# A change to a kernel

A Trainium2 kernel in raw Bass. Each change is traced through the code before it is run; then its result is given, and at the end why.

## The inputs

From the reference program:

~~~python
D_MODEL = 1024
BATCH = 1
SEQ = 256
DEPTH = 2
N_MIXERS = 2
N_A = (DEPTH + 1) // 2
N_B = DEPTH // 2
EPS = 1e-6
A_HEADS = 4
A_DQK = D_MODEL // 8
A_DV = D_MODEL // 4
A_CHUNK = 64
A_TOK = 2 * A_HEADS * A_DQK + 2 * A_HEADS * A_DV + 2 * A_HEADS
B_HEADS = 16
B_KV_HEADS = 2
B_GROUP = B_HEADS // B_KV_HEADS
B_HD = D_MODEL // 16
B_WINDOW = 128
B_BLOCK = 128
B_TOK = (B_HEADS + 2 * B_KV_HEADS) * B_HD
ROT_DIM = B_HD // 4
ROPE_THETA = 500000.0
N_MEM = 256
M_HEADS = 4
M_HD = D_MODEL // 8
M_Q = M_HEADS * M_HD
A_IN = A_TOK + M_Q
B_IN = B_TOK + M_Q
A_OUT = A_HEADS * A_DV + M_Q
B_OUT = B_HEADS * B_HD + M_Q
D_FF = 256 * ((8 * D_MODEL // 3 + 255) // 256)
DEPTH_2 = 1
CHUNK = 64
SSD_EXPAND = 2
SSD_INNER = SSD_EXPAND * D_MODEL
SSD_HEAD_DIM = 64
SSD_HEADS = SSD_INNER // SSD_HEAD_DIM
SSD_GROUPS = 4
SSD_HPG = SSD_HEADS // SSD_GROUPS
SSD_STATE = 128
SSD_CONV = 4
SSD_XBC = SSD_INNER + 2 * SSD_GROUPS * SSD_STATE
SCONV_DIM = D_MODEL
SCONV_K = 3
def setup_inputs(seed=0):
    out = dict(first_inputs(seed))
    for name, value in second_inputs(seed + 1).items():
        if name != "x":
            out[name + "_2"] = value
    return out
def setup_inputs(seed=0):
    import zlib
    import numpy as np
    out = dict(_drawn_inputs(seed))
    spreads = {}
    factors = {'mem_norm_g': 8.0,
     'ffn2_norm_g': 2.892,
     'xa_q_norm_g': 8.0,
     'xa_k_norm_g': 8.0,
     'a_h_norm_g': 3.782,
     'b_q_norm_g': 8.0,
     'b_k_norm_g': 8.0,
     'b_sinks': 200.0,
     'ssd_conv_b_2': 30.692,
     'norm_mix_w_2': 3.495,
     'd_skip_2': 57.0,
     'ssd_norm_w_2': 41.845,
     'norm_ffn_w_2': 5.353}
    for name, (base, spread) in spreads.items():
        noise = np.random.default_rng([zlib.crc32(name.encode()), seed]).standard_normal(out[name].shape)
        drawn = base * np.exp(spread * noise) if base else spread * noise
        out[name] = __import__('jax').numpy.asarray(drawn.astype(out[name].dtype))
    for name, factor in factors.items():
        out[name] = (out[name] * factor).astype(out[name].dtype)
    return out
~~~

## The kernel

This version passes the check below. Parts that the changes do not touch are left out, as marked.

~~~python
from contextlib import ExitStack
import concourse.bass as bass
import numpy as np
from concourse import mybir
F32 = mybir.dt.float32
F32R = mybir.dt.float32r
I32 = mybir.dt.int32
ALU = mybir.AluOpType
ACT = mybir.ActivationFunctionType
AXX = mybir.AxisListType.X
P = 128
T = 256
# ... lines 13 to 34 left out
    def at(self, step):
        return self.known[step] if self.known else 1
# ... lines 37 to 58 left out
    add("aproj", "d" * 8)
    add("sconv", "ggg" * 4)
    add("sproj", "dddd")
    add("w_o", "dddd")
    add("ffn4", ffn)
    return first, opens
def build(nc, a, out, known=None):
    U, OPENS = plan_units()
    NU = len(OPENS)
    fills = [sum(OPENS[v] for v in range(u + 1) if v % RING == u % RING) for u in range(NU)]
    counts = {e: Count((known or {}).get(e)) for e in ("vec", "act", "pe", "pool", "root")}
    vec, act_, pe_, pool_, root_ = (counts[e] for e in ("vec", "act", "pe", "pool", "root"))
    with ExitStack() as ctx:
        def sb(name, shape, dt=F32):
            return ctx.enter_context(nc.sbuf_tensor(name, shape, dt))
        def sem(name):
            return ctx.enter_context(nc.semaphore(name))
        w_raw = sb("w_raw", [P, RING, UNIT])
        w_hi = sb("w_hi", [P, RING, UNIT], F32R)
        w_lo = sb("w_lo", [P, RING, UNIT], F32R)
        x = sb("x", [P, 2, D])
        xg_hi = sb("xg_hi", [P, DT, T], F32R)
        xg_lo = sb("xg_lo", [P, DT, T], F32R)
        y_hi = sb("y_hi", [P, 16, T], F32R)
        y_lo = sb("y_lo", [P, 16, T], F32R)
        rstd = sb("rstd", [P, T])
        r2 = sb("r2", [P, T])
        norms = sb("norms", [P, 12])
        ssq, rn_v, rn_y, rn_t, rcol = norms[:, 0:4], norms[:, 4:6], norms[:, 6:8], norms[:, 8:10], norms[:, 10:12]
        ident = sb("ident", [P, P])
# ... lines 89 to 99 stand in the diff
        sinks = sb("sinks", [P, 16])
        inv_freq = sb("inv_freq", [P, 1])
        gain_qk = sb("gain_qk", [P, 2])
        gain_b = sb("gain_b", [P, 2])
        rope = band[:, 384:896].rearrange("p (k t) -> p k t", t=T)
        small = sb("small", [P, 64])
        mem_k = sb("mem_k", [P, 4, T])
        mem_v = sb("mem_v", [P, 2, 512])
        scr = sb("scr", [P, 14336])
        ps = ctx.enter_context(nc.psum_tensor("ps", [P, 8, 512], F32))
        STAT = 7
        def KB(at, size):
            return scr[:, int(at * 256):int((at + size) * 256)]
        def tiles(ap, n=T):
            return ap.rearrange("p (k t) -> p k t", t=n)
        rows, early = tiles(KB(12, 1.5), P), KB(13.5, 0.5)[0:24]
        pos = KB(39, 1).bitcast(I32)
        sq_out = tiles(KB(0, 8), D)
        gate_s, h_s = tiles(KB(8, 2)), tiles(KB(10, 2))
        memin = tiles(KB(24, 8), D)
        fin_gain, x_gain, yout = KB(12, 4), tiles(KB(16, 8), D), tiles(KB(24, 8), D)
        w_landed = [sem(f"w_landed{s}") for s in range(RING)]
        w_rounded = sem("w_rounded")
        w_split = sem("w_split")
        w_used = sem("w_used")
        drained = [sem(f"drained{b}") for b in range(RING)]
        loaded = sem("loaded")
        gain_loaded = sem("gain_loaded")
        x_loaded, mem_loaded = sem("x_loaded"), [sem(f"mem_loaded{q}") for q in range(4)]
        piece_landed = {(u, j): sem(f"piece_landed{u}{j}") for u, n in ((0, 4), (1, 2)) for j in range(n)}
        stored = sem("stored")
        rows_stored = sem("rows_stored")
# ... lines 132 to 140 left out
        vec_done, act_done, pe_done, pool_done = (sem(n) for n in ("vec_done", "act_done", "pe_done", "pool_done"))
# ... lines 142 to 190 left out
        def col(name, k=0):
            tile, at = GAIN[name]
            return cols[:, tile, at + k:at + k + 1]
# ... lines 194 to 217 left out
            return (xg_hi, xg_lo) if n else (y_hi, y_lo)
        nth = {int(p[0][3:]): k for k, p in enumerate(q for q in PHASES if q[0].startswith("ffn"))}
        a_q, a_k = tiles(KB(0, 4)), tiles(KB(4, 4))
        a_vt, a_v = tiles(KB(8, 8)), tiles(KB(16, 8), D)
        a_e, a_s = tiles(KB(24, 6), 384), tiles(KB(30, 6), 384)
        a_o = tiles(KB(36, 8))
        a_rows = tiles(KB(48, 8))
        GI, GF, GL, LOGF, CUM, GU, GM, GE = range(8)
        a_rden = tiles(KB(0, 4))
        a_h = tiles(KB(8, 8))
        a_hsq = tiles(KB(16, 8))
        u_col = small[:, 0:8]
        xq_a, xsq_a, p_a, pt_a = tiles(KB(44, 4)), tiles(KB(4, 4)), tiles(KB(16, 8)), tiles(KB(0, 8))
        m_stat, m_sum, m_inv, m_r, m_v, m_t = (small[:, 8 * k:8 * k + 8] for k in range(1, 7))
        b_x = tiles(KB(0, 10))
        b_kx = KB(10, 1)
        b_v = tiles(KB(11, 1), P)
        b_sqk, b_rv, b_ry, b_rt = (KB(at, 1) for at in (12, 13, 14, 15))
        b_sq = tiles(KB(36, 8), 512)
        b_sq_tiles = tiles(KB(36, 8))
        b_rows = KB(20, 1)[0:16]
        b_rot = tiles(KB(16, 4), 512)
        b_s = tiles(KB(24, 12), 384)
        b_pt = tiles(KB(36, 6), 384)
        B_STEPS = [(8, 1)] + [(2 * j, 2) for j in range(4)]
        xq_b, xsq_b, p_b, pt_b = tiles(KB(24, 4)), tiles(KB(28, 4)), tiles(KB(44, 8)), tiles(KB(28, 8))
        b_stat = sb("b_stat", [P, 5, 16, 2])
        b_r = sb("b_r", [P, 2, 16])
        b_rvt = small[:, 0:64]
# ... lines 247 to 257 stand in the diff
        s_zsq = tiles(KB(40, 4))
        g_v, g_y, g_t = KB(48, 2), KB(50, 2), KB(52, 2)
        s_gate = {("ga", tt): KB(16 + 4 * tt, 4) for tt in range(2)}
        s_gate.update({("gb", tt): g.rearrange("p a b -> p (a b)") for tt, g in enumerate((s_in, s_cv))})
        s_br = tiles(KB(32, 4), 512)
        s_merged = tiles(KB(36, 8), D)
        r_half = sb("r_half", [P, 2])
        def gate_bank(g, tt):
            return (4 + (U["ga"] + tt) % RING) if g == 0 else (2, 4 + (U["ga"] + 2) % RING)[tt]
        A_BANK, B_BANK = ((0, 3), (1, 2)), ((4, 5), (6, 7))
        ssd_small = sb("ssd_small", [P, 274])
        dt_bias, a_log = ssd_small[0:32, 0:1], ssd_small[0:32, 1:2]
        d_col, d_all = ssd_small[:, 2:18], ssd_small[:, 18:50]
        dt_col = ssd_small[:, 50:114]
        bias_col = ssd_small[:, 114:210]
        rise_col = ssd_small[:, 210:274].rearrange("p (b h) -> p h b", b=2)
        uses = [(kind, 4 * b + h) for kind, b in (("S", 0), ("S", 1), ("T", 0), ("T", 1), ("S", 2), ("S", 3), ("T", 2), ("T", 3))
                for h in range(4)]
        BANK = {use: 4 + (U["mixb"] + 4 + k) % RING for k, use in enumerate(uses)}
        BEFORE = {use: uses[k - 3] for k, use in enumerate(uses) if k > 2}
        def rot_bank(j):
            return ps[:, 2 + j % 2, :] if j else ps[:, STAT, :]
# ... lines 280 to 291 stand in the diff
        STEP_AT = {c: j for j, c in enumerate((9, 11, 12, 13, 15, 16, 17, 18))}
        GATED_AT = {12: (0,), 14: (1,), 15: (2,), 17: (3,), 20: (4, 5), 21: (6, 7)}
        SQUARED_AT = {13: (0,), 15: (1,), 16: (2,), 18: (3,), 21: (4, 5), 22: (6, 7)}
        def conv_tile(c):
            return 16 + 2 * c if c < 4 else 2 * (c - 4)
        def bank(u):
            return 4 + u % RING
        def wide(ap, n=2):
            return ap.unsqueeze(1).broadcast_to([ap.shape[0], n, ap.shape[1]])
        A_rows = nc.dram_tensor("ssd_decay_rows", (32, T), F32).ap()
        block = ctx.enter_context(nc.Block())
        @block.sync
        def _(sp):
            def load(u, src, i=0, split_cols=False):
                if isinstance(i, int) and u + 6 * i >= NU:
                    return
                if u >= RING:
                    sp.wait_ge(w_split, u - RING + 1 + 6 * i)
                raw = w_raw[:, u % RING, :]
                width = UNIT // len(src)
                for j, part in enumerate(src):
                    if split_cols:
                        dst = raw.rearrange("p (k c) -> p k c", k=4)[:, :, 256 * j:256 * j + 256]
                    else:
                        dst = raw[:, width * j:width * j + width].rearrange("p (k c) -> p k c", k=part.shape[1])
                    sp.dma_start(dst, part).then_inc(piece_landed[u, j] if u < 2 else w_landed[u % RING], 16)
            def ffn(f):
                u = U[f"ffn{f}"]
                def gate_up(v, i, n=0):
                    for half in range(2):
# ... lines 322 to 328 left out
                if f == 4:
                    sp.dma_start(fin_gain, a["final_norm_w_2"].partition_broadcast(P)).then_inc(fin_loaded, 16)
                with sp.Fori(0, (NI - 3) // 2) as n:
# ... lines 332 to 336 left out
            def small_inputs():
                sp.wait_ge(pool_done, pool_.at("rows 0"))
                for at, ap, n, tile in vec_rows[2:]:
                    w = ap.shape[1]
                    for c in range(0, P, w):
                        sp.dma_start(rows[at:at + n, tile, c:c + w], ap).then_inc(loaded, 16)
                for j in range(2):
                    sp.dma_start(gate_bias[:, j:j + 1], a["a_gate_b"][0][4 * j:4 * j + 4].unsqueeze(1)).then_inc(loaded, 16)
                for dst, src in ((dt_bias, a["dt_bias_2"]), (a_log, a["a_log_2"])):
                    sp.dma_start(dst, src[0].unsqueeze(1)).then_inc(loaded, 16)
                for dst, src in ((sinks[:, :], a["b_sinks"]), (d_all, a["d_skip_2"]), (pos, a["positions"])):
                    sp.dma_start(dst, src[0].partition_broadcast(P)).then_inc(loaded, 16)
                sp.dma_start(inv_freq[:, :], a["inv_freq"]).then_inc(loaded, 16)
            def mem():
                load(U["mem"], g_pieces(a["mem_w_kv"], 0))
                for j in (1, 2):
                    load(U["mem"] + j, g_src(a["mem_w_kv"], 256 * j))
                sp.dma_start(x[:, :, :], a["x"][0].rearrange("(k p) d -> p k d", p=P)).then_inc(x_loaded, 16)
                load(U["mem"] + 3, g_src(a["mem_w_kv"], 768))
            def mixa():
                for j, c in enumerate([A_GATES] + [256 * k for k in range(12)][:4] + [D + 256 * k for k in range(4)]
                                      + [A_TOK, A_TOK + 256] + [2 * D + 256 * k for k in range(4)]):
                    load(U["mixa"] + j, g_src(a["a_w_in"][0], c))
                for j in range(6):
                    load(U["mixa_out"] + j, d_src(a["a_w_out"][0], 256 * j))
            def mixb():
                for j, c in enumerate([B_TOK, B_TOK + 256, D] + [256 * k for k in range(4)]):
                    load(U["mixb"] + j, g_src(a["b_w_in"][0], c))
                for j, k in enumerate((4, 5, 0, 1, 2, 3)):
                    load(U["mixb_out"] + j, d_src(a["b_w_out"][0], 256 * k))
            def ssd():
                w = a["w_in_2"][0]
                load(U["dt"], g_src(w, SSD_DT))
# ... lines 370 to 375 stand in the diff
                xbc = [SSD_XBC + 2048 + 256 * j for j in range(4)] + [SSD_XBC + 256 * j for j in range(4)]
                xz = [c + 256 * j for j in range(4) for c in (SSD_XBC + 1024, 0)]
                z = [1024 + 256 * j for j in range(4)]
                for c, at in enumerate(xbc + xz + z):
                    load(U["bc"] + c, g_src(w, at))
                    if c == 6:
                        sp.wait_ge(vec_done, vec.at("S A 1"))
                        sp.dma_start(A_rows, s_A).then_inc(rows_stored, 16)
                    if c in A_LOAD_AT:
                        decay_rows(A_LOAD_AT[c])
                for name, c in (("ga", SSD_GA), ("gb", SSD_GB)):
                    for j in range(4):
                        load(U[name] + j, row_src(w, 512 * (j % 2), c + 512 * (j // 2)))
                        if name == "ga" and 20 + j in A_LOAD_AT:
                            decay_rows(A_LOAD_AT[20 + j])
                for j in range(8):
                    load(U["aproj"] + j, row_src(a["w_ssd_proj_2"][0], 512 * (j % 4), 512 * (j // 4)))
                for j in range(4):
                    for k, c in enumerate((SSD_SC, SSD_SX, SSD_SB)):
                        load(U["sconv"] + 3 * j + k, g_src(w, c + 256 * j))
                for j in range(4):
                    load(U["sproj"] + j, row_src(a["w_sconv_proj_2"][0], 512 * (j % 2), 512 * (j // 2)))
                for j in range(4):
                    load(U["w_o"] + j, d_src(a["w_o_2"][0], 256 * j))
            for name, _, _ in PHASES:
                if name.startswith("ffn"):
                    ffn(int(name[3:]))
                elif name != "final":
                    {"mem": mem, "mixa": mixa, "mixb": mixb, "ssd": ssd}[name]()
            def store(tt, h):
                f = slice(512 * h, 512 * h + 512)
                sp.dma_start(out[0][tt * P:tt * P + P, f], yout[:, tt, f]).then_inc(stored, 16)
            sp.wait_ge(vec_done, vec.at("out 0 1"))
            store(0, 1)
            sp.wait_ge(act_done, act_.at("out 0 0"))
            store(0, 0)
            sp.wait_ge(vec_done, vec.at("out 1 1"))
            store(1, 1)
            sp.wait_ge(stored, 64)
        @block.gpsimd
        def _(pool):
            pool.memset(rows[:, :, :], 0.0).then_inc(pool_done, pool_("rows 0"))
            pool.memset(ones[:, :], 1.0).then_inc(pool_done, pool_("ones"))
            pool.memset(ident[:, :], 0.0).then_inc(pool_done, pool_("ident 0"))
            pool.wait_ge(pool_done, pool_.at("ident 0"))
            pool.affine_select(out=ident[:, :], in_=ident[:, :], compare_op=ALU.not_equal, fill=1.0, base=0,
                               pattern=[[-1, P]], channel_multiplier=1).then_inc(pool_done, pool_("ident"))
            def fill(dst, name, steps):
                pool.memset(dst, 0.0).then_inc(pool_done, pool_(name + " 0"))
# ... lines 425 to 434 left out
            fill(rotate[:, :], "rotate", [s for j in (0, B_HD) for s in (
                (rotate[:, j:j + 8], -1.0, -j - 8, [[-1, 8]], ALU.not_equal),
                (rotate[:, j + 8:j + 16], 1.0, -j, [[-1, 8]], ALU.not_equal))])
            fill(swap[:, :], "swap", [(swap[:, 0:64], 1.0, -64, [[-1, 64]], ALU.not_equal),
                                      (swap[:, 64:P], 1.0, 0, [[-1, 64]], ALU.not_equal)])
# ... lines 440 to 458 left out
            def weigh(j):
                for h in range(4 * j, 4 * j + 4):
                    pool.wait_ge(act_done, act_.at(f"S e {h} 2"))
                    pool.wait_ge(vec_done, vec.at(f"S CB {h // 8}"))
                    pool.tensor_tensor(e_slot(h), e_slot(h), s_cb[:, h // 8:h // 8 + 1], ALU.mult).then_inc(pool_done, pool_(f"S s {h}"))
            def ssd():
# ... lines 465 to 472 left out
                for c in range(24):
                    if c - 1 in STEP_AT:
                        weigh(STEP_AT[c - 1])
# ... lines 476 to 481 left out
        def _(act):
# ... lines 483 to 759 left out
            def ssd(n, gain):
# ... lines 761 to 781 left out
                def conv_silu(c):
# ... lines 783 to 785 left out
                    act.activation(s_x[:, t0:t0 + 2], s_cv[:, q:q + 2], ACT.Silu).then_inc(act_done, act_(f"S x {c}"))
# ... lines 787 to 790 left out
                def exps(j):
                    use("exp")
                    for h in range(4 * j, 4 * j + 4):
                        if h % 2 == 0:
                            act.wait_ge(vec_done, vec.at(f"S seg {h}"))
                            for i in (h, h + 1):
                                act.activation(e_slot(i)[:, 0, P:2 * P], a_slot(i)[:, 0, P:], ACT.Exp,
                                               bias=bias_col[:, 64 + i:65 + i]).then_inc(act_done, act_(f"S e {i} 1"))
                        for b in range(2):
                            e = e_slot(h)[:, 0, 2 * b * P:2 * b * P + P]
                            act.activation(e, e, ACT.Exp, bias=bias_col[:, 32 * b + h:32 * b + h + 1]).then_inc(act_done, act_(f"S e {h} {2 * b}"))
                for c in range(28):
# ... lines 803 to 805 left out
                    if c - 1 in STEP_AT and first:
                        exps(STEP_AT[c - 1])
# ... lines 808 to 813 left out
                    if c - 1 in STEP_AT and not first:
                        exps(STEP_AT[c - 1])
# ... lines 816 to 870 left out
            def z_square(i):
                act.wait_ge(vec_done, vec.at(f"S yz {i}"))
                act.activation(s_z[i], s_x[:, 2 * i:2 * i + 2], ACT.Square).then_inc(act_done, act_(f"S zsq {i}"))
            def high_tiles(ks):
                for k in ks:
                    act.wait_ge(vec_done, vec.at(f"S yn {k}"))
                    act.activation(y_hi[:, k], s_x[:, k], ACT.Copy).then_inc(act_done, act_(f"S hi {k}"))
# ... lines 878 to 917 left out
        def _(dve):
# ... lines 919 to 992 left out
            def evac(dst, u, i=0, scale=1.0, r=None):
                dve.wait_ge(w_used, u + 1 + 6 * i)
                dve.scalar_tensor_tensor(out=dst, in0=tiles(ps[:, bank(u), :]), scalar=scale, in1=wide(rstd[:, :] if r is None else r),
                                         op0=ALU.mult, op1=ALU.mult).then_inc(drained[u % RING], 1)
            def ffn(f, n, gain, factor):
# ... lines 998 to 1030 left out
                if f == 0:
                    next(extra)
                    dve.wait_ge(pe_done, pe_.at("vectors"))
                    dve.tensor_copy(cols[:, 0, N_EARLY:], ps[:, STAT, N_EARLY:P]).then_inc(vec_done, vec("cols 0"))
                    dve.tensor_copy(cols[:, 1:, :], ps[:, STAT, P:3 * P].rearrange("p (a b) -> p a b", a=2)).then_inc(vec_done, vec("cols"))
                    dve.wait_ge(vec_done, vec.at("cols"))
# ... lines 1037 to 1251 left out
                        dve.tensor_tensor(b_s[:, h % 8], ps[:, BANK["S", h], 0:384], window[:, :], ALU.add).then_inc(vec_done, vec(f"B s {h}"))
# ... lines 1253 to 1333 left out
            def ssd(n, gain, factor):
# ... lines 1335 to 1342 left out
                dve.wait_ge(vec_done, vec.at("S dt x"))
                dve.scalar_tensor_tensor(out=s_dtl, in0=s_dtx, scalar=-1.0, in1=s_dtx, op0=ALU.mult, op1=ALU.min).then_inc(vec_done, vec("S -abs"))
                for e in range(2):
                    dve.tensor_copy(d_col[64 * e:64 * e + 64], d_all[64 * e:64 * e + 64].rearrange("p (j e) -> p e j", e=2)[:, e]).then_inc(vec_done, vec(f"S d {e}"))
                dve.tensor_scalar(r_half[:, :], rcol, 0.5, None, ALU.mult).then_inc(vec_done, vec("S r half"))
                def dt_rows():
                    dve.wait_ge(act_done, act_.at("S softplus"))
                    dve.scalar_tensor_tensor(out=s_dt, in0=s_dtx, scalar=0.0, in1=s_dtl, op0=ALU.max, op1=ALU.add).then_inc(vec_done, vec("S dt"))
                    dve.wait_ge(vec_done, vec.at("S dt"))
                    dve.tensor_scalar(s_dA, s_dt, a_log, -1.0, ALU.mult, ALU.mult).then_inc(vec_done, vec("S dA"))
                    dve.wait_ge(vec_done, vec.at("S dA"))
                    for b in range(2):
                        blk = slice(b * P, b * P + P)
                        dve.tensor_tensor_scan(s_A[:, blk], ones[0:32, 0:1].broadcast_to([32, P]), s_dA[:, blk], 0.0, ALU.mult,
                                               ALU.add).then_inc(vec_done, vec(f"S A {b}"))
                    dve.wait_ge(vec_done, vec.at("S A 1"))
                    dve.tensor_scalar(s_nA, s_A, -1.0, None, ALU.mult).then_inc(vec_done, vec("S -A"))
                    dve.wait_ge(vec_done, vec.at("S -A"))
                    dve.tensor_scalar(s_cross[:, 0:P], s_nA[:, 0:P], s_A[:, P - 1:P], None, ALU.add).then_inc(vec_done, vec("S cross"))
                def taps(c, at):
                    q, k0 = 2 * (c % 2), U["bc"] + at
                    for tap_ in (2, 1, 0):
                        s = 3 - tap_
                        for t in range(2):
                            if tap_ == 2:
                                dve.wait_ge(act_done, act_.at(f"S tap {c} {t}"))
                                dve.wait_ge(drained[k0 % RING], fills[k0])
                            else:
                                dve.wait_ge(vec_done, vec.at(f"S tap{tap_ + 1} {c} {t}"))
                            dve.scalar_tensor_tensor(out=s_cv[:, q + t, s:], in0=s_in[:, q + t, 0:T - s], scalar=col(f"conv_w{tap_}", conv_tile(c) + t),
# ... lines 1373 to 1391 stand in the diff
                def skip(j):
                    for t in range(2):
                        k = 2 * j + t
                        dve.wait_ge(pe_done, pe_.at(f"S y {4 * j + 3}"))
                        dve.scalar_tensor_tensor(out=s_x[:, k], in0=s_x[:, k], scalar=d_col[:, k:k + 1], in1=ps[:, 2 + j % 2, t * T:t * T + T],
                                                 op0=ALU.mult, op1=ALU.add).then_inc(vec_done, vec(f"S y {k}"))
                def gate_z(i):
                    dve.wait_ge(act_done, act_.at(f"S z {i}"))
                    dve.wait_ge(vec_done, vec.at(f"S y {2 * i + 1}"))
                    dve.tensor_tensor(s_x[:, 2 * i:2 * i + 2], s_x[:, 2 * i:2 * i + 2], s_z[i], ALU.mult).then_inc(vec_done, vec(f"S yz {i}"))
                def group_root(i):
                    dve.wait_ge(pe_done, pe_.at(f"S zsum {4 * i + 3}"))
                    root(g_y, ps[:, STAT if i == 0 else 1, :], g_v, g_y, g_t, 1.0 / 512)
                def normed(ks):
                    for k in ks:
                        dve.scalar_tensor_tensor(out=s_x[:, k], in0=s_x[:, k], scalar=col("ssd_norm", k), in1=tiles(g_y)[:, k // 4 % 2],
                                                 op0=ALU.mult, op1=ALU.mult).then_inc(vec_done, vec(f"S yn {k}"))
                def lows(ks):
                    for k in ks:
                        dve.wait_ge(act_done, act_.at(f"S hi {k}"))
                        dve.tensor_tensor(y_lo[:, k], s_x[:, k], y_hi[:, k].bitcast(F32), ALU.subtract).then_inc(vec_done, vec(f"S lo {k}"))
                for c in range(28):
                    if c:
                        split(U["bc"] + c + 2)
                    if c == 1:
                        dt_rows()
                    if c == 4:
                        dve.wait_ge(pe_done, pe_.at("S cols"))
                        dve.tensor_copy(dt_col, ps[:, STAT, 0:64]).then_inc(vec_done, vec("S dt_col"))
                        dve.tensor_copy(ssd_small[:, 114:274], ps[:, STAT, 64:224]).then_inc(vec_done, vec("S bias_col"))
                    if c in (7, 8):
# ... lines 1423 to 1432 stand in the diff
                        gate_z(i)
                    if c in (21, 24):
                        group_root((c - 21) // 3)
                    if c == 22:
                        normed(range(0, 8))
                    if c == 23:
                        lows(range(0, 8))
                    if c == 24:
                        normed(range(8, 12))
                    if c == 25:
# ... lines 1443 to 1450 stand in the diff
                    elif c in Z_AT:
                        i = Z_AT[c]
                        if i > 5:
                            dve.wait_ge(act_done, act_.at(f"S x {i + 4}"))
                        evac(s_z[i], U["bc"] + c)
                for j in range(8):
                    k = U["aproj"] + j
                    split(k + 2)
                    if j % 4 == 3:
                        g = j // 4
                        for tt in range(2):
                            dve.wait_ge(w_used, k + 1)
                            dve.wait_ge(act_done, act_.at(f"S ga {g} {tt}"))
                            dve.scalar_tensor_tensor(out=s_merged[:, tt, 512 * g:512 * g + 512], in0=s_gate["ga", tt][:, 512 * g:512 * g + 512], scalar=1.0,
                                                     in1=ps[:, A_BANK[g][tt], :], op0=ALU.add, op1=ALU.mult).then_inc(vec_done, vec(f"S am {g} {tt}"))
                u = U["sconv"]
                dve.tensor_tensor(r2[:, :], rstd[:, :], rstd[:, :], ALU.mult).then_inc(vec_done, vec("S r2"))
                dve.wait_ge(vec_done, vec.at("S r2"))
                def conv_gated(j):
                    k, q = u + 3 * j, j % 2
                    dve.wait_ge(drained[(k + 2) % RING], fills[k + 2])
                    dve.wait_ge(vec_done, vec.at(f"S stap0 {j} 1"))
                    dve.tensor_tensor(sc_b[:, q], sc_b[:, q], sc_v[:, q], ALU.mult).then_inc(vec_done, vec(f"S sy {j}"))
                for j in range(4):
                    k, q = u + 3 * j, j % 2
                    split(k + 2)
                    if j:
                        conv_gated(j - 1)
                    evac(tiles(sc_c[:, q]), k, r=r2[:, :])
# ... lines 1480 to 1533 left out
            dve.memset(block_ones[:, :], 0.0).then_inc(vec_done, vec("block_ones 0"))
            dve.memset(head_rows[:, :, :], 0.0).then_inc(vec_done, vec("head_rows 0"))
            dve.wait_ge(vec_done, vec.at("head_rows 0"))
            for j in range(2):
                dve.memset(block_ones[64 * j:64 * j + 64, 64 * j:64 * j + 64], 1.0).then_inc(vec_done, vec(f"block_ones {j + 1}"))
# ... lines 1539 to 1545 left out
            dve.tensor_copy(cols[:, 0, 0:N_EARLY], ps[:, STAT, 0:N_EARLY]).then_inc(vec_done, vec("mem gain"))
# ... lines 1547 to 1613 left out
        def _(pe):
            def block_passes(dst, wsl, w_at, xh, xl, start, stop, inc=None):
                s = wsl
                hi, lo = w_hi[:, s, w_at:w_at + P], w_lo[:, s, w_at:w_at + P]
                pe.matmul(dst, hi, xh, start=start, stop=False, skip_group_check=True)
                pe.matmul(dst, hi, xl, start=False, stop=False, skip_group_check=True)
                last = pe.matmul(dst, lo, xh, start=False, stop=stop, skip_group_check=True)
                return last
            def row_passes(dst, xh, xl, s, at, start, stop, width=512):
                hi, lo = w_hi[:, s, at:at + width], w_lo[:, s, at:at + width]
                pe.matmul(dst, xh, hi, start=start, stop=False, skip_group_check=True)
                pe.matmul(dst, xh, lo, start=False, stop=False, skip_group_check=True)
                return pe.matmul(dst, xl, hi, start=False, stop=stop, skip_group_check=True)
# ... lines 1627 to 1661 left out
            def mem_turn_in(q):
                pe.wait_ge(mem_loaded[q], 16)
                for k in (2 * q, 2 * q + 1):
                    for tt in range(2):
                        last = pe.transpose(block_of(0, k)[:, tt * P:tt * P + P], memin[:, tt, k * P:k * P + P], ident[:, :])
# ... lines 1667 to 1693 left out
            def d_unit(u, it=0, Y=None, y0=0, start=False, norm=None, hidden=None):
# ... lines 1695 to 1697 left out
                for j, (tt, h) in enumerate(quarters(norm or 0)):
                    tok = slice(tt * P, tt * P + P)
                    if j == 3 and norm == len(PHASES) - 1:
                        pe.wait_ge(vec_done, vec.at("F partial"))
                        for c, dst in ((0, quarter(tt, h)[:, 0:256]), (256, ps[:, STAT, 0:256])):
                            for k in range(2):
                                last = row_passes(dst, yh[:, y0 + k, tok], yl[:, y0 + k, tok], s, k * D + 512 * h + c,
# ... lines 1705 to 1718 left out
            def turn(n, j):
# ... lines 1720 to 1722 left out
                for k in range(4 * h, 4 * h + 4):
                    last = pe.transpose(block_of(n, k)[:, tt * P:tt * P + P], x[:, tt, k * P:k * P + P], ident[:, :])
                if tt:
                    last.then_inc(turned, 1)
            def token_row(n):
                pe.wait_ge(rs_vec, root_.at(f"norm {n}") + 3)
                for tt in range(2):
                    last = pe.matmul(ps[:, STAT, tt * P:tt * P + P], rcol[:, tt:tt + 1].broadcast_to([P, P]), ident[:, :], start=True, stop=True)
                last.then_inc(stat_done, 1)
            def ffn(f, n):
# ... lines 1733 to 1737 left out
                if f == 0:
                    mem_values(u - 2)
                    pe.wait_ge(loaded, 16 * N_SMALL)
                    for tile in range(3):
                        last = pe.transpose(ps[:, STAT, tile * P:tile * P + P], rows[:, tile, :], ident[:, :])
                    last.then_inc(pe_done, pe_("vectors"))
                gate_up(u + 1, 1, norm=n)
                def hidden(i):
                    pe.wait_ge(ffn_h, 2 * (NI * nth[f] + i) + 2)
                    for fb in range(2):
                        for tt in range(2):
                            last = pe.transpose(ps[:, 6, fb * T + tt * P:fb * T + tt * P + P], h_s[:, tt, fb * P:fb * P + P], ident[:, :])
# ... lines 1750 to 1784 left out
            def mem_values(u):
                for mt in range(2):
                    for k in range(4):
                        evacuated(u + k // 2)
                        last = pe.transpose(ps[:, 2 + mt, k * P:k * P + P], tiles(KB(32, 4))[:, k, mt * P:mt * P + P], ident[:, :])
# ... lines 1790 to 1792 left out
            def selector(h, rows_=4):
                return ident[0:rows_, h:h + 1].broadcast_to([rows_, P])
# ... lines 1795 to 1806 left out
            def mem_turn(tag, p, base, free):
                free()
                for h in range(4):
                    for tt in range(2):
                        pe.wait_ge(vec_done, vec.at(f"{tag} m p {2 * h + tt}"))
                        for mt in range(2):
                            last = pe.transpose(half(base + h, mt)[:, tt * P:tt * P + P], p[:, 2 * h + tt, mt * P:mt * P + P], ident[:, :])
# ... lines 1814 to 1821 left out
            def mixa(n):
# ... lines 1823 to 1831 left out
                for tt in range(2):
                    last = pe.transpose(ps[:, STAT, 4 * tt:4 * tt + 4], g[:, GU, tt * P:tt * P + P], ident[0:4, 0:4])
# ... lines 1834 to 1846 left out
                for h in range(4):
                    pe.wait_ge(vec_done, vec.at(f"A s {h}"))
                    pe.matmul(ps[0:4, STAT, 0:T], head_rows[:, h, :], a_s[:, h, 0:T], start=h == 0, stop=False, skip_group_check=True)
                    last = pe.matmul(ps[0:4, STAT, P:T], head_rows[:, h, :], a_s[:, h, T:], start=False, stop=h == 3, skip_group_check=True)
# ... lines 1851 to 1853 left out
                for j in range(2):
# ... lines 1855 to 1860 left out
                    if j == 0:
                        evacuated(u + 8)
                        for b in range(4):
                            for k in range(4):
                                last = pe.transpose(ps[:, b, k * P:k * P + P], a_vt[:, 4 * (b % 2) + k, (b // 2) * P:(b // 2) * P + P], ident[:, :])
                        last.then_inc(pe_done, pe_("A v"))
                for h in range(4):
                    pe.wait_ge(act_done, act_.at("A v 3"))
                    for e in range(2):
                        c = h * T + e * P
                        pe.matmul(half(h, e), a_v[:, 0, c:c + P], a_s[:, h, 0:T], start=e == 0, stop=False, skip_group_check=True)
                        last = pe.matmul(half(h, e)[:, P:], a_v[:, 1, c:c + P], a_s[:, h, T:], start=False, stop=e == 1, skip_group_check=True)
# ... lines 1873 to 1900 left out
            def mixb(n):
                u, v = U["mixb"], U["mixb_out"]
                def pair(j):
# ... lines 1904 to 1910 left out
                    pe.matmul(rot_bank(j)[:, 0:w * T], rotate[:, :], b_x[:, t0:t0 + w].rearrange("p a b -> p (a b)"), start=True,
# ... lines 1912 to 1934 left out
                def turn_probs(b):
                    for h in range(4 * b, 4 * b + 4):
                        bank_free("T", h)
                        pe.wait_ge(vec_done, vec.at(f"B p {h} 1"))
                        for o in (0, P, 2 * P):
                            last = pe.transpose(ps[:, BANK["T", h], o:o + P], b_s[:, h % 8, o:o + P], ident[:, :])
                        last.then_inc(pe_done, pe_(f"B pT {h}"))
                def values(b):
                    if b:
                        pe.wait_ge(vec_done, vec.at(f"B lo {b - 1}"))
                    for h in range(4 * b, 4 * b + 4):
# ... lines 1946 to 1951 left out
                        pe.matmul(o[:, P:], b_v[:, 0, vh], pt[:, P:2 * P], start=True, stop=False, skip_group_check=True)
                        last = pe.matmul(o[:, P:], b_v[:, 1, vh], pt[:, 2 * P:], start=False, stop=True, skip_group_check=True)
# ... lines 1954 to 1968 left out
                pe.matmul(ps[:, STAT, T:], block_ones[:, :], b_sqk, start=True, stop=True).then_inc(pe_done, pe_("B sum"))
# ... lines 1970 to 1976 left out
                for kt in range(2):
                    pe.transpose(ps[:, STAT, kt * P:kt * P + P], b_x[:, 9, kt * P:kt * P + P], ident[:, :])
                pe.matmul(ps[:, STAT, T:], swap[:, :], b_x[:, 8], start=True, stop=True).then_inc(pe_done, pe_("B k v"))
# ... lines 1980 to 1989 left out
                for tt in range(2):
                    last = pe.transpose(ps[:, STAT, T + 16 * tt:T + 16 * tt + 16], b_rows[:, tt * P:tt * P + P], ident[0:16, 0:16])
                last.then_inc(pe_done, pe_("B qcol"))
                pe.wait_ge(vec_done, vec.at("B sin 4"))
                out_unit(0)
                scores(1)
                turn_probs(0)
                values(0)
                out_unit(1)
                turn_probs(1)
                values(1)
                scores(2)
                scores(3)
                out_unit(2)
                out_unit(3)
                for b in (2, 3):
                    turn_probs(b)
                    values(b)
                    out_unit(b + 2)
            def ssd(n):
                g_unit(U["dt"], offs=(0,), norm=n)
                def columns():
                    pe.wait_ge(vec_done, vec.at("S cross"))
                    for k, r in enumerate((s_dt[:, 0:P], s_dt[:, P:], s_nA[:, 0:P], s_nA[:, P:], s_cross[:, 0:P], s_A[:, 0:P], s_A[:, P:])):
                        last = pe.transpose(ps[:, STAT, 32 * k:32 * k + 32], r, ident[0:32, 0:32])
                    last.then_inc(pe_done, pe_("S cols"))
                def products(half_):
                    pe.wait_ge(act_done, act_.at(f"S x {2 + half_}"))
                    for g in (2 * half_, 2 * half_ + 1):
                        b, c = s_x[:, 16 + g], s_x[:, 20 + g]
                        pe.matmul(ps[:, g, 0:T], b[:, 0:P], c, start=True, stop=True)
# ... lines 2021 to 2030 stand in the diff
                        pe.wait_ge(vec_done, vec.at("S CB 3"))
                    else:
                        pe.wait_ge(vec_done, vec.at(f"S y {2 * j - 3}"))
                    pe.wait_ge(vec_done, vec.at(f"S xdt {j} 1"))
                    for h in range(4 * j, 4 * j + 4):
                        pe.wait_ge(pool_done, pool_.at(f"S s {h}"))
# ... lines 2037 to 2044 stand in the diff
                        pe.wait_ge(vec_done, vec.at("S xdt 7 1"))
                    if i == 4:
                        pe.wait_ge(vec_done, vec.at("S CB 1"))
                    pe.wait_ge(pool_done, pool_.at(f"S zsq {i}"))
                    pe.matmul(half(STAT if i < 4 else 1, i // 2), ones[:, :], s_zsq[:, i % 4], start=i % 2 == 0,
                              stop=i % 2 == 1, skip_group_check=True).then_inc(pe_done, pe_(f"S zsum {i}"))
                def gate_unit(name, j):
                    g = j // 2
                    if name == "gb":
                        pe.wait_ge(act_done, act_.at(f"S ga {g} 1"))
                    elif j == 0:
                        evacuated(U["ga"] - 3)
                        evacuated(U["ga"] - 2)
                    elif j == 2:
                        evacuated(U["ga"] - 1)
                        pe.wait_ge(vec_done, vec.at("S y 13"))
                    row_unit(U[name] + j, [gate_bank(g, tt) for tt in range(2)], (xg_hi, xg_lo), 4 * (j % 2), j % 2 == 0, j % 2 == 1)
                for c in range(28):
                    if c < 20:
                        g_unit(U["bc"] + c)
                    else:
                        gate_unit("ga" if c < 24 else "gb", c % 4)
                    if c == 0:
                        token_row(n)
                    if c == 3:
                        columns()
                    if c in (6, 7):
                        products(c - 6)
                    if c - 2 in STEP_AT:
                        scan(STEP_AT[c - 2])
                    if c in STEP_AT:
                        x_turned(STEP_AT[c])
                    for i in {20: range(4), 22: (4, 5), 23: (6, 7)}.get(c, ()):
                        z_sum(i)
                for j in range(8):
                    g = j // 4
                    if j == 0:
                        pe.wait_ge(vec_done, vec.at("S y 15"))
                        pe.wait_ge(vec_done, vec.at("S CB 0"))
# ... lines 2084 to 2089 left out
                def merged_turn(g):
                    pe.wait_ge(vec_done, vec.at(f"S merged {g} 1"))
                    for k in range(4):
                        for tt in range(2):
                            last = pe.transpose(ps[:, B_BANK[g][k // 2], (k % 2) * T + tt * P:(k % 2) * T + tt * P + P],
                                                s_merged[:, tt, 512 * g + P * k:512 * g + P * k + P], ident[:, :])
# ... lines 2096 to 2111 left out
            pe.wait_ge(pool_done, pool_.at("ident"))
            mem_turn_in(0)
            pe.wait_ge(gain_loaded, 32)
            pe.transpose(ps[:, STAT, 0:N_EARLY], early, ident[0:N_EARLY, 0:N_EARLY]).then_inc(pe_done, pe_("mem gain"))
# ... lines 2116 to 2140 left out
~~~

## The check

Each version is built for the chip and then run in the instruction-level simulator with its race detector on. The run must end, and the outputs must be finite and agree with the reference within bounds. A version can fail by a data race, a semaphore race, a deadlock, NaN or inf, wrong values, a read of memory that it has not written, or a refusal by the build. The simulator fills memory that was never written with NaN and refuses most reads of bytes that still belong to an earlier tile.

## Change 1, to the kernel above

~~~diff
--- before.py
+++ after.py
@@ -89,11 +89,9 @@
         ones = sb("ones", [P, P])
         cols = sb("cols", [P, 3, P])
         mask = sb("mask", [P, 384])
-        band = sb("band", [P, 896])
+        band = sb("band", [P, 1536])
         window = band[:, 0:384]
-        block_ones = sb("block_ones", [P, P])
-        rotate = sb("rotate", [P, P])
-        swap = sb("swap", [P, P])
+        block_ones, rotate, swap = (band[:, 896 + k * P:1024 + k * P] for k in range(3))
         pair_rows = sb("pair_rows", [P, 32])
         head_rows = sb("head_rows", [P, 4, 4])
         gate_bias = sb("gate_bias", [4, 2])
@@ -247,11 +245,11 @@
         BLOCKS = ((0, P), (P, 384))
         sc_c, sc_prod, sc_v, sc_b = (tiles(KB(at, 4), 512) for at in (8, 12, 16, 20))
         s_x = tiles(KB(0, 24))
-        s_xdt = tiles(KB(24, 6), 768)
+        s_xdt = tiles(KB(24, 4), 512)
         s_cb = tiles(KB(40, 6), 384)
         s_A = KB(46, 1)[0:32]
-        s_Ab = tiles(KB(30, 8))
-        s_e, s_e2 = tiles(KB(47, 9), 384), tiles(band[:, 0:768], 384)
+        s_Ab = tiles(KB(28, 8))
+        s_e, s_e2, s_e3 = tiles(KB(47, 9), 384), tiles(band[:, :], 384), tiles(KB(36, 3), 384)
         s_in, s_cv = mem_k, tiles(mem_v[:, :, :].rearrange("p a b -> p (a b)"))
         s_nA, s_dtx, s_dtl, s_dt, s_dA, s_cross = (KB(24 + k, 1)[0:32] for k in range(6))
         s_z = [s_x[:, 16 + 2 * i:18 + 2 * i] for i in range(4)] + [s_in[:, 0:2], s_in[:, 2:4], s_cv[:, 0:2], s_cv[:, 2:4]]
@@ -280,12 +278,14 @@
         def half(b, h):
             return ps[:, b, (h % 2) * T:(h % 2) * T + T]
         def e_slot(h, n=1):
-            i = h % 8
-            return s_e[:, i:i + n] if i < 6 else s_e2[:, i - 6:i - 6 + n]
+            i = h % 12
+            return s_e[:, i:i + n] if i < 6 else s_e2[:, i - 6:i - 6 + n] if i < 10 else s_e3[:, i - 10:i - 10 + n]
         def pair02(h):
             return e_slot(h, 2).rearrange("p h (b t) -> p h b t", b=3)[:, :, 0::2]
         def a_slot(h, n=1):
             return s_Ab[:, h % 8:h % 8 + n]
+        def x_bank(j):
+            return 0 if j % 2 else STAT
         A_LOAD_AT = {8: 0, 9: 1, 15: 2, 17: 3, 18: 4, 19: 5, 21: 6, 22: 7}
         CONV_AT = {c if c < 8 else 2 * c - 8: c for c in range(12)}
         Z_AT = {9 + 2 * i if i < 4 else 12 + i: i for i in range(8)}
@@ -370,6 +370,7 @@
                 def decay_rows(j):
                     if j == 0:
                         sp.wait_ge(rows_stored, 16)
+                        sp.wait_ge(pe_done, pe_.at("S cols"))
                     if j > 1:
                         sp.wait_ge(act_done, act_.at(f"S e {4 * j - 5} 1"))
                     sp.dma_start(a_slot(4 * j, 4), A_rows[4 * j:4 * j + 4, :].partition_broadcast(P)).then_inc(rows_landed[j % 2], 16)
@@ -1373,19 +1374,19 @@
                                                      in1=s_cv[:, q + t, s:], op0=ALU.mult, op1=ALU.add).then_inc(vec_done, vec(f"S tap{tap_} {c} {t}"))
                 def times_dt(j):
                     dve.wait_ge(pe_done, pe_.at(f"S xT {j}"))
-                    if j > 2:
-                        dve.wait_ge(pe_done, pe_.at(f"S y {4 * j - 9}"))
+                    if j > 1:
+                        dve.wait_ge(pe_done, pe_.at(f"S y {4 * j - 5}"))
                     for tt in range(2):
-                        dst = s_xdt[:, tt, 256 * (j % 3):256 * (j % 3) + 256].rearrange("p (h e) -> p h e", e=64)
+                        dst = s_xdt[:, tt, 256 * (j % 2):256 * (j % 2) + 256].rearrange("p (h e) -> p h e", e=64)
                         dtc = dt_col[:, 32 * tt + 4 * j:32 * tt + 4 * j + 4].unsqueeze(2).broadcast_to([P, 4, 64])
-                        dve.tensor_tensor(dst, ps[:, STAT, tt * T:tt * T + T].rearrange("p (h e) -> p h e", e=64), dtc,
+                        dve.tensor_tensor(dst, ps[:, x_bank(j), tt * T:tt * T + T].rearrange("p (h e) -> p h e", e=64), dtc,
                                           ALU.mult).then_inc(vec_done, vec(f"S xdt {j} {tt}"))
                 def segments(j):
                     for h in (4 * j, 4 * j + 2):
                         dve.wait_ge(rows_landed[j % 2], 16 * (j // 2) + 16)
                         dve.wait_ge(vec_done, vec.at("S bias_col"))
-                        if h > 7:
-                            dve.wait_ge(pe_done, pe_.at(f"S y {h - 7}"))
+                        if h > 11:
+                            dve.wait_ge(pe_done, pe_.at(f"S y {h - 11}"))
                         rise = rise_col[:, h:h + 2].unsqueeze(3).broadcast_to([P, 2, 2, P])
                         dve.tensor_tensor(pair02(h), a_slot(h, 2).rearrange("p h (b t) -> p h b t", b=2), rise,
                                           ALU.min).then_inc(vec_done, vec(f"S seg {h}"))
@@ -1423,10 +1424,12 @@
                         for g in (2 * c - 14, 2 * c - 13):
                             dve.wait_ge(pe_done, pe_.at(f"S CB {g}"))
                             dve.tensor_tensor(s_cb[:, g], ps[:, g, 0:384], mask[:, :], ALU.mult).then_inc(vec_done, vec(f"S CB {g}"))
+                    if c in STEP_AT:
+                        segments(STEP_AT[c])
+                    if c - 1 in STEP_AT:
+                        times_dt(STEP_AT[c - 1])
                     if c - 1 in CONV_AT:
                         taps(CONV_AT[c - 1], c - 1)
-                    if c - 1 in STEP_AT:
-                        times_dt(STEP_AT[c - 1])
                     if c - 3 in STEP_AT:
                         skip(STEP_AT[c - 3])
                     for i in GATED_AT.get(c, ()):
@@ -1443,8 +1446,6 @@
                         normed(range(12, 16))
                     if c > 25:
                         lows(range(4 * c - 96, 4 * c - 92))
-                    if c in STEP_AT:
-                        segments(STEP_AT[c])
                     if c in CONV_AT:
                         q = 2 * (CONV_AT[c] % 2)
                         evac(s_in[:, q:q + 2], U["bc"] + c)
@@ -2021,10 +2022,10 @@
                         pe.matmul(ps[:, g, T:384], b[:, P:], c[:, P:], start=True, stop=True).then_inc(pe_done, pe_(f"S CB {g}"))
                 def x_turned(j):
                     pe.wait_ge(act_done, act_.at(f"S x {j + 4}"))
-                    pe.wait_ge(vec_done, vec.at(f"S xdt {j - 1} 1" if j else "S bias_col"))
+                    pe.wait_ge(vec_done, vec.at(f"S xdt {j - 2} 1" if j > 1 else "S CB 0" if j else "S bias_col"))
                     for tt in range(2):
                         for t in range(2):
-                            last = pe.transpose(ps[:, STAT, tt * T + t * P:tt * T + t * P + P], s_x[:, 2 * j + t, tt * P:tt * P + P], ident[:, :])
+                            last = pe.transpose(ps[:, x_bank(j), tt * T + t * P:tt * T + t * P + P], s_x[:, 2 * j + t, tt * P:tt * P + P], ident[:, :])
                     last.then_inc(pe_done, pe_(f"S xT {j}"))
                 def scan(j):
                     if j < 2:
@@ -2037,8 +2038,8 @@
                         e, t = h % 2, h % 4 // 2
                         o = ps[64 * e:64 * e + 64, 2 + j % 2, t * T:t * T + T]
                         w = e_slot(h)[:, 0]
-                        pe.matmul(o, s_xdt[:, 0, 64 * (h % 12):64 * (h % 12) + 64], w[:, 0:T], start=True, stop=False, skip_group_check=True)
-                        pe.matmul(o[:, P:], s_xdt[:, 1, 64 * (h % 12):64 * (h % 12) + 64], w[:, T:], start=False, stop=True,
+                        pe.matmul(o, s_xdt[:, 0, 64 * (h % 8):64 * (h % 8) + 64], w[:, 0:T], start=True, stop=False, skip_group_check=True)
+                        pe.matmul(o[:, P:], s_xdt[:, 1, 64 * (h % 8):64 * (h % 8) + 64], w[:, T:], start=False, stop=True,
                                   skip_group_check=True).then_inc(pe_done, pe_(f"S y {h}"))
                 def z_sum(i):
                     if i == 0:
~~~

### Trace

Step 1. The hunks in order.
- Hunk 1: `band` grows from 896 to 1536 floats. `block_ones`, `rotate` and `swap` become its columns 896:1024, 1024:1152 and 1152:1280.
- Hunk 2: `s_xdt` goes to KB 24-28 with two buffers, `s_Ab` from KB 30-38 to 28-36, `s_e2` to four slots, and `s_e3` is new at KB 36-39.
- Hunk 3: `e_slot` uses `h % 12`. `x_bank(j)` gives bank 0 for odd j and STAT (7) for even j.
- Hunk 4: SP also waits for `S cols` before row load 0.
- Hunk 5: `times_dt` and `segments` change their reuse waits, and `times_dt` reads `x_bank(j)`.
- Hunks 6 and 7: on DVE, `segments` then `times_dt` now come before `taps`; `segments` used to come after `skip`.
- Hunk 8: `x_turned` has new waits and a new bank.
- Hunk 9: `scan` indexes `s_xdt` by `h % 8`.

Step 2. Space. `band` adds 2560 bytes and three 512-byte tensors go, so the net is +1024. UNIT and RING are not printed. One column piece of 256 over 8 k-tiles, `BEFORE` with k - 3, and banks 4 to 6 point to 2048 and 3. Then the weights take 73728, `x` 8192, `xg` 16384, `y` 32768, `rstd` and `r2` 2048, `ident` and `ones` 1024, `cols` and `mask` 3072, `band` 6144, `mem_k` and `mem_v` 8192, and `scr` 57344: 208896. The small tensors (norms 48, sinks 64, pair_rows 128, head_rows 64, small 256, b_stat 640, b_r 128, ssd_small 1096, others about 36) add about 2460. The total of 211356 is under about 212,800, with about 1.4 KB left for padding. It fits unless a left-out line allocates more.

Step 3. Shapes. `tiles(band, 384)` gives 4 slots, `KB(36,3)` is 768 floats for 2, and `KB(24,4)` gives [P,2,512]. Pairs start at even h: h=4 takes `s_e[4:6]`, h=8 takes `s_e2[2:4]`, h=10 takes `s_e3[0:2]`. No pair crosses an edge.

Step 4. Are the constants in `band` destroyed too early? Slot 8 is columns 768:1152 and slot 9 is 1152:1536, first written by segments(2) at c=12 of ssd. The printed readers are `rotate` in `pair`, `block_ones` at "B sum" and `swap` at "B k v", all in mixb, an earlier phase whose PE results DVE consumed. At setup, Pool fills `rotate` and `swap` while DVE clears `block_ones`, on disjoint columns. The fill of `window` is left out; only a memset of the whole band would hurt.

Step 5. Does the DMA into KB 28-32 hit live rows? `s_dA` is KB 28 and `s_cross` is KB 29. `s_cross` is read by PE in `columns()`, which increments `S cols`; `sp.wait_ge(pe_done, pe_.at("S cols"))` covers that. `s_dA` is last read by the scans, before "S cross", which PE waited for. Load 1 (KB 32-36) follows in SP order. The SP wait sits at c=8 and PE reaches `columns` at c=3, so there is no cycle.

Step 6. `s_xdt` at KB 24-28 covers `s_nA`, `s_dtx`, `s_dtl` and `s_dt`. times_dt(0) waits for xT 0, issued on PE after the `S cols` transposes, and matmuls complete in order. That ends the rows' life.

Step 7. Ring of two. times_dt(j) writes columns 256*(j%2) and waits for `S y {4*j-5}`: j=2 gives y 3, j=5 gives y 15, j=7 gives y 23, always the last head of step j-2. `scan` reads 64*(h%8): h=4 gives 256, h=20 gives 256, h=31 gives 448. These agree.

Step 8. Slot reuse. segments waits for `S y {h-11}`: h=12 waits for y 1 (slots 0,1), h=22 for y 11 (slots 10,11), h=30 for y 19 (slots 6,7). Heads h-12 and h-11 are both finished by PE order. ACT writes the middle block only after `S seg h`, and Pool only after `S e h 2`.

Step 9. PSUM bank 0. It held CB 0, read by DVE at c=7. x_turned(1) waits for `S CB 0`. Odd j=3 waits for xdt 1, j=7 for xdt 5. STAT: j=0 waits for `S bias_col`, j=2 for xdt 0, j=6 for xdt 4. Each wait names the previous read of the same bank. Banks 2 and 3 hold y, bank 1 takes later z sums, and units use 4 to 6. Afterwards z_sum waits for `S xdt 7 1`, which also covers xdt 6 in STAT. aproj writes bank 0 only after `S y 15`, later in DVE order than xdt 7. No collision is left.

Step 10. Does the DVE move make a cycle? segments(2) at c=12 needs row load 2, behind load of unit 15, which needs the split of unit 12 (DVE c=10), and `S e 3 1` from ACT c=10. segments(3) at c=13 needs load 17 (split 14, c=12), exps(1) at ACT c=12, and y 3 from PE c=11. ACT c=12 needs at most DVE's evac at c=12. taps(10), now later within c=13, feed x_turned(6) at PE c=17.
segments(4) at c=15 needs the split of unit 15 (c=13), exps(2) at ACT c=13 and scan(1) at PE c=13; even if ACT c=13 holds silu 10, its taps came at DVE c=13.
segments(7) at c=18 needs split 19 (c=17), exps(5) at ACT c=17, and y 19 from scan(4) at PE c=17, whose xdt 4 is at DVE c=16 and whose y 5 is in skip(2) at c=15.

Step 11. times_dt waits. times_dt(1) at c=12 needs PE c=11, where scan(0) uses xdt 0 (c=10). times_dt(3) at c=14 needs y 7 and xT 3 at PE c=13, where scan(1) needs xdt 1 (c=12). times_dt(6) at c=18 needs scan(4) at PE c=17. times_dt(7) at c=19 needs scan(5) at PE c=18, whose xdt 5 is at c=17 and y 7 at skip(3), c=16. x_turned(7) needs S x 11, taps at c=15. Every wait points backwards. Some ACT and Pool loop lines are left out.

Step 12. Late overlays. `g_v`, `g_y`, `g_t` (KB 48-54) cover slots 0 to 4. group_root(0) waits for zsum 3, after scan(7) in PE's c=20. `s_e3` was last read at h=23, and `s_merged` (KB 36-44) comes after aproj matmuls. `s_br` (KB 32-36) lay under `s_Ab` before as well; its writer is left out, but the last row load is read before scan(7).

Step 13. Same-engine order on DVE: segments, times_dt and taps share no buffer; taps keep their own `drained` and tap waits. dt_col is safe through `S bias_col`, xT 0 and the in-order counts.

Step 14. No fault is found. The riskiest new access is the row DMA over `s_cross`, closed by the `S cols` wait; next is the shared bank 0, closed by `S CB 0`. What remains open is the narrow space and the left-out loops. The forecast is a pass.

Verdict before the run: it passes the check (chance of passing: 86 in 100).

### Result

The version passed the check. It also gave the right result on a Trainium2 chip.

## Why change 1 passed

A near version failed with a data race:

~~~text
RaceCondition: Single-core race (core 0)
WRITE(scr) without proper synchronization with prior op READ(scr) which is PE instruction #5546, but this WRITE is only synchronized with PE instructions through #5493. The current op is SDMA packets on HWDGE queue of SP (qSPDynamicHW) engines 0,1,2,3,4,5,6,7,8,9,10,11,12,13,14,15 (#387 on engine 0).
Prior Instruction I-9426 :  PE Matmult out=[dt.float32@ps_set+3712:[[4096, 128], [1, 32]]] in=[dt.float32@ident_set:[[128, 32], [1, 32]], dt.float32@scr_set+7424:[[14336, 32], [1, 128]]] start_tensor_calc=True stop_tensor_calc=True is_transpose=True tile_size=(32, 128) tile_position=(0, 0) 
[cut]
~~~

From that version to this one:

~~~diff
--- before.py
+++ after.py
@@ -371,4 +371,5 @@
                     if j == 0:
                         sp.wait_ge(rows_stored, 16)
+                        sp.wait_ge(pe_done, pe_.at("S cols"))
                     if j > 1:
                         sp.wait_ge(act_done, act_.at(f"S e {4 * j - 5} 1"))
~~~

The weakest place is the first row load. With `s_Ab = tiles(KB(28, 8))`, `a_slot(0, 4)` covers KB 28 to 32. `s_dA` is KB 28 and `s_cross` is KB 29, and `columns()` on PE still transposes `s_cross`.

SP's older waits, `vec.at("S A 1")` and `rows_stored`, cover the two DVE scans, which read `s_dA`. They do not cover `s_cross`, which DVE writes later and PE reads later still. The added `sp.wait_ge(pe_done, pe_.at("S cols"))` covers both: PE waits for `S cross` before the transposes, and the last transpose increments `S cols`.

The near version differs only by that line. Its message names a transpose, PE #5546, reading `scr_set+7424` on 32 partitions, 128 wide. 7424 / 256 is 29, so this is `s_cross[:, 0:P]`. Its output `ps+3712` is 7 * 512 + 128, which is STAT at k = 4, again that row. The write is a DMA on SP's queue synchronized with PE only through #5493. The old place, KB 30 to 38, lay clear of both rows.

The rule comes from the code and the message: a DMA may overwrite the row only once SP's waits cover its reader, as the wait on `S cols` does here. Harm on a chip without the wait was not run.

The trace in hindsight. The forecast was right. Step 5 decided it: it found `s_dA` and `s_cross` under the load and closed both with `S cols`; the near version's message confirms the `s_cross` part and does not name `s_dA`.

Step 9 is false where it says "units use 4 to 6": `gate_bank` gives bank 2 for g = 1, tt = 0. There `pe.wait_ge(vec_done, vec.at("S y 13"))` protects the last even step's sums.

Step 2 inferred UNIT and RING, and its total of 211356 rests partly on that; the result settles that the space suffices. Step 4 left open the fill of `window`, steps 10 and 11 the left-out ACT and Pool lines, and step 12 the writer of `s_br`; the pass settles these for the simulator's run.

To carry over. When a change moves a DMA destination within a shared scratch buffer, list every row now under it and check that the issuing queue waits for each row's last reader; a wait on the data being copied need not cover them.
